# A change to a kernel

A Trainium2 kernel in raw Bass. Each change is traced through the code before it is run; then its result is given, and at the end why.

## The inputs

From the reference program:

~~~python
D_MODEL = 1024
BATCH = 1
SEQ = 512
DEPTH = 2
GRID_W = 64
CTX_LEN = 256
D_MIX = D_MODEL
HEAD_DIM = 64
POOL_GROUPS = 4
POOL_WINDOWS = (2, 4, 8, 16)
POOL_DIM = D_MIX // 4
POOL_GROUP_DIM = POOL_DIM // POOL_GROUPS
NA_HEADS = (D_MIX - POOL_DIM) // 2 // HEAD_DIM
NA_DIM = NA_HEADS * HEAD_DIM
NA_KH = 8
NA_KW = 16
RET_HEADS = (D_MIX - POOL_DIM - NA_DIM) // HEAD_DIM
RET_DIM = RET_HEADS * HEAD_DIM
RET_CHUNK = 128
D_FF = 2816
CONV_W = 3
ROPE_BASE = 10000.0
ROT_QUARTER = HEAD_DIM // 4
EPS = 1e-6
NEG_INF = -1e30
IN_SIZES = (POOL_DIM, NA_DIM, NA_DIM, NA_DIM, RET_DIM, RET_DIM, RET_DIM, RET_DIM)
IN_DIM = sum(IN_SIZES)
SPLIT_POINTS = tuple(int(s) for s in np.cumsum(IN_SIZES)[:-1])
DEPTH_2 = 1
MEM_TOKENS = 256
MLA_HEADS = 8
MLA_NOPE = 64
MLA_ROPE = 32
MLA_V = 64
MLA_Q_RANK = 256
MLA_KV_RANK = 128
Q_BLOCK = 128
HY_WIDTH = D_MODEL - MLA_HEADS * MLA_V
HY_ORDER = 2
HY_DIRS = 2
HY_BANDS = 16
HY_EMB = 1 + 2 * HY_BANDS
HY_FFN = 64
HY_TARGET = 1e-2
OFF_Q = 0
def setup_inputs(seed=0):
    out = dict(first_inputs(seed))
    for name, value in second_inputs(seed + 1).items():
        if name != "x":
            out[name + "_2"] = value
    return out
def setup_inputs(seed=0):
    import zlib
    import numpy as np
    out = dict(_drawn_inputs(seed))
    spreads = {}
    factors = {'norm1_g': 3.088,
     'na_rpb': 8.0,
     'ret_gn_g': 7.065,
     'norm2_g': 2.959,
     'conv_b': 2.903,
     'q_norm_g_2': 3.444,
     'hy_freq_2': 5.769,
     'attn_out_g_2': 3.779,
     'hy_out_g_2': 3.539,
     'cross_norm_g_2': 8.0,
     'mem_norm_g_2': 8.0,
     'ffn_norm_g_2': 2.827,
     'b_route_group_2': 23.953,
     'b_route_expert_2': 14.23,
     'final_norm_g_2': 7.795}
    for name, (base, spread) in spreads.items():
        noise = np.random.default_rng([zlib.crc32(name.encode()), seed]).standard_normal(out[name].shape)
        drawn = base * np.exp(spread * noise) if base else spread * noise
        out[name] = __import__('jax').numpy.asarray(drawn.astype(out[name].dtype))
    for name, factor in factors.items():
        out[name] = (out[name] * factor).astype(out[name].dtype)
    return out
~~~

## The kernel

This version passes the check below. Parts that the changes do not touch are left out, as marked.

~~~python
import contextlib
import dataclasses
import math
import numpy as np
import concourse.bass as bass
from concourse import mybir
from concourse.alu_op_type import AluOpType as ALU
F32 = mybir.dt.float32
F32R = mybir.dt.float32r
ACT = mybir.ActivationFunctionType
AX = mybir.AxisListType.X
P = 128
D = 1024
KT = D // P
S = 512
CTX = 256
T = S + CTX
DEPTH = 2
# ... lines 19 to 21 left out
HEAD = 64
# ... lines 23 to 27 left out
STRIP = 2048
RING = 3
# ... lines 30 to 37 left out
MOD_FIRST = 2 * D // 256
MOD_STRIPS = DEPTH * 6 * D // 256
MOD_CONTEXT, MOD_SECOND = 24, 32
# ... lines 41 to 43 left out
CONVOLVED_AHEAD = 10
POOL, NAQ, NAK, RQ, RK, GATE, NAV, RV, NPX = 0, 2, 5, 8, 11, 14, 17, 20, 23
MIXED = (0, 1, 2, 3, 4, 8, 9, 10)
MQ, MKV, MKR, HY = 0, 2, 3, 4
def strip_plan():
    plan = []
    r = np.arange
    off = np.cumsum([0, 256, 384, 384, 384, 384, 384, 384, 384])
    feature = np.concatenate([r(off[i], off[i + 1]) for i in (0, 1, 2, 4, 5, 7, 3, 6)])
    modulation = [(("w_mod", l), r(D), r(c, c + 256)) for l in range(DEPTH) for c in range(0, 6 * D, 256)]
# ... lines 54 to 60 stand in the diff
            plan.append((("w_up", l), r(D), np.concatenate([r(m * P, m * P + P), D_FF + r(m * P, m * P + P)])))
        for c in range(0, D, P):
            for half in range(2):
                plan.append((("w_down", l), r(half * 1408, half * 1408 + 1408), r(c, c + P)))
    plan.append((("w_in_2", 0), r(D), r(0, 256)))
    plan.append((("w_in_2", 0), r(D), r(256, 416)))
    for c in range(0, 1536, 256):
        plan.append((("w_in_2", 0), r(D), 416 + r(c, c + 256)))
    plan.append((("w_uq_2", 0), r(256), r(768)))
    nope = np.concatenate([h * 128 + r(64) for h in range(MLA_HEADS)])
    plan.append((("w_ukv_2", 0), r(128), np.concatenate([nope, nope + 64])))
# ... lines 72 to 80 left out
WIDTH = [len(rows) // P * len(cols) for _, rows, cols in PLAN]
# ... lines 82 to 85 left out
class Columns:
    def __init__(self):
        self.at, self.n = {}, 0
    def add(self, name, count):
        self.at[name] = self.n
# ... lines 91 to 160 left out
        first = q < 80
# ... lines 162 to 202 left out
def pack_bias(rpb):
    out = np.empty((DEPTH, 3, 4, 2, P, 256), np.float32)
    for i in range(4):
# ... lines 206 to 213 left out
        out[:, :, i] = picked.reshape(DEPTH, 3, 2, P, 256)
    return out.transpose(0, 1, 2, 4, 3, 5).reshape(DEPTH * 12, P, 512)
def lay_out(x):
    x = {k: np.asarray(v) for k, v in x.items()}
    out = dict(constants())
    stream = np.zeros((STRIPS, P, STRIP), np.float32)
    for i, ((name, l), rows, cols) in enumerate(PLAN):
# ... lines 221 to 226 stand in the diff
    experts[:, :, 2 * STRIP:] = x["w_down_2"][0].reshape(EXPERTS, 2, P, D).transpose(0, 2, 1, 3).reshape(EXPERTS, P, STRIP)
    out["experts"] = experts
    out["last_gain"] = np.broadcast_to(x["final_norm_g_2"], (P, D))
# ... lines 230 to 232 left out
    out["tokens"] = np.concatenate([x["x"][0].T.reshape(KT, P, S), x["ctx"][0].T.reshape(KT, P, CTX)], axis=2).transpose(1, 0, 2)
    out["memory"] = x["mem_2"][0].T.reshape(KT, P, 256).transpose(1, 0, 2)
    route = np.concatenate([x["w_route_group_2"][0], x["w_route_expert_2"][0]], axis=1)
    out["route"] = np.zeros((P, KT, 64), np.float32)
    out["route"][:, :, 0:36] = route.reshape(KT, P, 36).transpose(1, 0, 2)
# ... lines 238 to 241 left out
class Signal:
    def __init__(self, nc, name):
        self.sem = nc.alloc_semaphore(name)
        self.base = self.n = 0
    def up(self, by=1):
        self.n += by
        return self.sem
    def at(self, k):
        return self.base + k
# ... lines 251 to 255 left out
def settle(engine, instruction, signal):
    instruction.then_inc(signal.up(), 1)
    engine.wait_ge(signal.sem, signal.now())
class Unit:
    def __init__(self, need, weight, tiles, partitions, width, rows=None, first=0, onto=False, carry=False):
        self.need, self.weight, self.tiles, self.rows, self.onto, self.carry = need, weight, tiles, rows, onto, carry
        self.partitions, self.width, self.first = partitions, width, first
        self.pieces = [(a, b) for a, b in ((first, min(first + width, 512)), (512, first + width)) if a < b]
class Deferred:
    def __init__(self, b, l, which, need_ctx, squares, rstd, rooms):
        self.b, self.l, self.which = b, l, which
        self.first = 0 if need_ctx else CTX
        self.width = T if need_ctx else S
        self.squares, self.rstd = tiles_in(self.width, squares)[0:4], rstd[:, 0:self.width]
        self.rooms = rooms
        self.segments = [(0, S, CTX - self.first, 0)] + ([(S, T, 0, 1)] if need_ctx else [])
        self.area, self.offset = b.ps[:, 3072:4096], self.first
        shift = 0 if which == 0 else 3 * KT
        self.shift = lambda k: b.mods[:, l, :, shift + k]
    def high(self, act, k):
        room = self.rooms[k][1]
        for a, z, to, s in self.segments:
            act.activation(self.b.rounded(room[:, to:to + z - a]), self.b.h[:, k, a:z], ACT.Identity,
                           scale=self.b.gains[:, self.l, s, self.which, k:k + 1])
# ... lines 280 to 282 left out
        for a, z, to, s in self.segments:
# ... lines 284 to 287 left out
    def square(self, act, k):
        squared, added = self.b.sig("squared"), self.b.sig("squares_added")
# ... lines 290 to 292 left out
        act.activation(dst, self.b.h[:, k, 0:self.width], ACT.Square).then_inc(squared.up(), 1)
    def add_squares(self, dve):
        squared, added = self.b.sig("squared"), self.b.sig("squares_added")
        total = self.squares[0]
        for k in range(1, KT):
            dve.wait_ge(squared.sem, squared.at(k + 1))
# ... lines 299 to 306 left out
    def on_scalar(self, act):
        for k in range(KT):
            self.square(act, k)
        self.root(act, self.area)
    def on_vector(self, dve):
        self.add_squares(dve)
        self.invert(dve)
# ... lines 314 to 319 left out
    def root(self, act, area):
        summed, rooted = self.b.sig("summed"), self.b.sig("rooted")
        act.wait_ge(summed.sem, summed.at(1))
        act.activation(self.rstd, area[:, 0:self.width], ACT.Sqrt, scale=1.0 / D, bias=EPS).then_inc(rooted.up(), 1)
    def invert(self, dve):
        rooted, vstep = self.b.sig("rooted"), self.b.sig("vector_step")
# ... lines 326 to 341 left out
class FilterFeatures:
    def __init__(self, b):
        self.b = b
        self.h = tiles_in(S, b.big[:, 16384:17408])
        b.features = self.h[1]
        self.steps = b.h[0:64, 0:2, S:T]
        self.done, self.ready, self.sined = b.sig("features_done"), b.sig("reduced"), b.sig("sined")
    def on_tensor(self, pe, i):
        b = self.b
        if i == 2:
            pe.wait_ge(b.hyena_landed, 64)
            pe.matmul(b.bank(1)[0:64, :], b.v("w1", 0, 64)[0:33, :], b.work[0:33, 10240:10240 + S], start=True, stop=True).then_inc(self.done.up(), 1)
        if i == 5:
            pe.wait_ge(self.sined.sem, self.sined.at(1))
            pe.matmul(b.bank(3)[0:64, :], b.v("w2", 0, 64)[0:64, :], self.h[0][0:64, :], start=True, stop=True).then_inc(self.done.up(), 1)
    def on_vector(self, dve, i):
        b, vstep = self.b, self.b.sig("vector_step")
        if i == 0:
            dve.memset(self.h[1][64:65, :], 1.0)
        if i in (2, 5):
            n = i // 5
            value = self.h[n][0:64, :]
            dve.wait_ge(self.done.sem, self.done.at(n + 1))
            settle(dve, dve.tensor_scalar(value, b.bank(1 + 2 * n)[0:64, :], b.v("hy_f", n)[0:64, :], b.v("hy_f", 2 + n)[0:64, :], ALU.add, ALU.mult), vstep)
            b.sine(dve, value.rearrange("p (a c) -> p a c", a=2), self.steps, vstep).then_inc(self.ready.up(), 1)
    def on_scalar(self, act, i):
        b = self.b
        if i == 2:
            act.wait_ge(b.hyena_landed, 64)
            decay = b.work[:, 8192:10240]
            act.activation(decay, decay, ACT.Abs)
        if i in (3, 6):
            n = i // 6
            act.wait_ge(self.ready.sem, self.ready.at(n + 1))
            act.activation(self.h[n][0:64, :], self.h[n][0:64, :], ACT.Sin).then_inc(self.sined.up(), 1)
class PairNorm:
    offset = 0
    def __init__(self, b, rooms, totals, passing, rstd, first_rstd):
        self.b, self.rooms, self.totals, self.passing, self.rstd, self.first_rstd = b, rooms, totals, passing, rstd, first_rstd
        self.areas = [b.bank(6), b.bank(7)]
# ... lines 382 to 389 left out
    def on_scalar(self, act):
        b = self.b
        squared, added, varied, rooted = b.sig("squared"), b.sig("squares_added"), b.sig("varied"), b.sig("rooted")
        for n in range(2 * KT):
            k, which = divmod(n, 2)
            if n >= 4:
                act.wait_ge(added.sem, added.at(n - 3))
            dst = self.totals[which] if k == 0 else self.passing[which]
            act.activation(dst, b.x[:, k, :], ACT.Square, scale=b.v("final_g", k) if which else 1.0).then_inc(squared.up(), 1)
        for which, root in ((1, self.rstd), (0, self.first_rstd)):
            act.wait_ge(varied.sem, varied.at(2))
            act.activation(root, root, ACT.Sqrt).then_inc(rooted.up(), 1)
# ... lines 402 to 410 left out
    def on_vector(self, dve):
        b = self.b
        squared, added, varied, rooted, vstep = b.sig("squared"), b.sig("squares_added"), b.sig("varied"), b.sig("rooted"), b.sig("vector_step")
        for n in range(2, 2 * KT):
            k, which = divmod(n, 2)
            dve.wait_ge(squared.sem, squared.at(n + 1))
            if n >= 4:
                dve.wait_ge(added.sem, added.at(n - 3))
            total = self.totals[which]
            dve.tensor_tensor(total, total, self.passing[which], ALU.add).then_inc(added.up(), 1)
        dve.wait_ge(b.sig("summed").sem, b.sig("summed").at(1))
        settle(dve, dve.tensor_scalar(self.first_rstd, self.areas[0], 1.0 / D, EPS, ALU.mult, ALU.add), varied)
        settle(dve, dve.tensor_scalar(self.rstd, self.first_rstd, EPS, None, ALU.mult), vstep)
        settle(dve, dve.scalar_tensor_tensor(out=self.rstd, in0=self.areas[1], scalar=1.0 / D, in1=self.rstd, op0=ALU.mult, op1=ALU.add), varied)
        dve.wait_ge(rooted.sem, rooted.at(1))
        settle(dve, dve.reciprocal(self.rstd, self.rstd), vstep)
# ... lines 427 to 430 left out
class OutputNorm:
    offset = 0
    def __init__(self, b, rooms, root):
        self.b, self.rooms, self.root = b, rooms, root
# ... lines 435 to 447 left out
    def on_scalar(self, act):
        pass
    def on_vector(self, dve):
        pass
    def before(self, pe, i):
        pass
class MemoryNorm:
    offset = 0
    def __init__(self, b, rooms, memory, squares, rstd, token_rstd):
        self.b, self.rooms, self.memory, self.squares, self.rstd, self.token_rstd = b, rooms, memory, squares, rstd, token_rstd
        self.areas = [b.bank(7, 256), b.bank(6)]
        self.token_area = b.bank(7)[:, 256:258]
# ... lines 460 to 464 left out
        return act.activation(self.b.rounded(self.rooms[k][1]), value, ACT.Identity, scale=gain)
# ... lines 466 to 480 left out
    def on_scalar(self, act):
        b = self.b
        act.wait_ge(b.sig("summed").sem, b.sig("summed").at(1))
        for root, area in ((self.rstd[0], self.areas[0]), (self.token_rstd, self.token_area), (self.rstd[1], self.areas[1])):
            act.activation(root, area, ACT.Sqrt, scale=1.0 / D, bias=EPS).then_inc(b.sig("rooted").up(), 1)
    def on_vector(self, dve):
        b = self.b
        for n, root in enumerate((self.rstd[0], self.token_rstd)):
            dve.wait_ge(b.sig("rooted").sem, b.sig("rooted").at(n + 1))
            settle(dve, dve.reciprocal(root, root), b.sig("vector_step"))
# ... lines 491 to 501 left out
class ModulationProducts:
    def __init__(self, b, first, count, bank, partial, resident=None):
        self.b, self.first, self.count, self.partial, self.resident = b, first, count, partial, resident
        assert count <= 16
        self.partial_ps = bank[:, 0:256]
        self.sums_ps = b.bank(2, 256) if resident else bank[:, 256:512]
        self.copied, self.summed = b.sig("partial_copied"), b.sig("partial_summed")
    def products(self, pe, n):
        b = self.b
        if self.resident:
            strip, landed = self.resident[n]
            pe.wait_ge(landed, 16)
        else:
            strip = b.strip(pe, len(b.freed_at))
        at = 2 * n
# ... lines 517 to 526 left out
    def copy(self, act):
        act.wait_ge(self.b.done.sem, self.end)
        act.activation(self.partial, self.partial_ps, ACT.Copy).then_inc(self.copied.up(), 1)
# ... lines 530 to 534 left out
    def finish(self, dve):
        b, vstep = self.b, self.b.sig("vector_step")
        dve.wait_ge(self.summed.sem, self.summed.at(1))
        ps = self.sums_ps[:, 0:64].rearrange("p (t n s) -> p n t s", t=2, s=2)
        pairs = lambda a: a.rearrange("p (n t) -> p n t", t=2)
        for l in range(DEPTH):
            a = max(2 * self.first, l * 48)
            z = min(2 * (self.first + self.count), (l + 1) * 48)
            for s in range(2):
                if a < z:
                    settle(dve, dve.tensor_tensor(pairs(b.mods[:, l, s, a - l * 48:z - l * 48]), ps[:, a // 2 - self.first:z // 2 - self.first, :, s],
                                                  pairs(b.v(("b_mod", l), a - l * 48, z - a)), ALU.add), vstep)
                for which, name, m in ((0, "norm1_g", 1), (1, "norm2_g", 4)):
# ... lines 548 to 553 stand in the diff
        self.signals = {}
        self.twins = {}
        def alloc(name, cols, twin=False):
            at = (nc.sbuf_base + 31) // 32 * 32
            area = nc.alloc_sbuf_tensor(name, [P, cols], F32)[:, :]
# ... lines 559 to 562 left out
        self.h = alloc("h", KT * T).rearrange("p (k t) -> p k t", k=KT)
        self.xn = alloc("xn", KT * (T + 2), twin=True)
        self.big = alloc("big", 17664, twin=True)
# ... lines 566 to 569 left out
        self.mods = alloc("mods", DEPTH * 2 * 48).rearrange("p (l s m) -> p l s m", l=DEPTH, s=2)
        self.gains = alloc("gains", DEPTH * 2 * 2 * KT).rearrange("p (l s n k) -> p l s n k", l=DEPTH, s=2, n=2)
        self.small = alloc("small", 128)
        self.work = alloc("work", 10872, twin=True)
        self.ps = nc.alloc_psum_tensor("ps", [P, 4096], F32)[:, :]
        self.ident = self.base[:, 0:P]
        self.ones = self.base[:, P:2 * P]
# ... lines 577 to 585 left out
        self.cond = self.work[:, 10376:10872].rearrange("p (k s) -> p k s", k=KT)
        self.cond_kept = self.small[:, 104:120].rearrange("p (k s) -> p k s", k=KT)
# ... lines 588 to 593 left out
        self.landed = [nc.alloc_semaphore(f"strip_landed_{i}") for i in range(RING)]
        self.done = self.sig("product_done")
        self.joined = None
    def sig(self, name):
        if name not in self.signals:
            self.signals[name] = Signal(self.nc, name)
        return self.signals[name]
# ... lines 601 to 615 left out
    def v(self, name, i=0, n=1):
        a = VEC[name] + i
        return self.vec[:, a:a + n]
    def bank(self, b, width=512, rows=P, first=0):
        return self.ps[first:first + rows, b * 512:b * 512 + width]
# ... lines 621 to 627 stand in the diff
                sp.wait_ge(self.done.sem, self.freed_at[i - RING])
# ... lines 629 to 634 stand in the diff
        a = (i % RING) * STRIP
        return self.ring[:, a:a + WIDTH[i]]
    def rounded(self, area):
        return self.twins[area.tensor.name][:, area.offset:area.offset + area.shape[1]]
# ... lines 639 to 642 left out
    def split_ahead(self, count, first=None):
        views = []
        first = len(self.freed_at) if first is None else first
# ... lines 646 to 650 left out
    def high_ahead(self, act, views):
        strip_high = self.sig("strip_high")
        for n, value, high in views:
            self.split_high(act, self.strip(act, n), high).then_inc(strip_high.up(), 1)
# ... lines 655 to 667 left out
    def strips_freed(self, count):
        self.freed_at += [self.done.now()] * count
    def load(self, items):
        landed = self.sig("inputs_landed")
        with self.stage() as block:
            @block.scalar
            def _(act):
                for dst, src in items:
                    act.dma_start(dst, src).then_inc(landed.up(16), 16)
                act.wait_ge(landed.sem, landed.now())
# ... lines 678 to 684 stand in the diff
        strip_high, strip_low = self.sig("strip_high"), self.sig("strip_low")
        slots = 8 // banks_each
        ahead, self.ahead = self.ahead, 0
        last_unit = {s: i for i, u in enumerate(units) for s in u.need}
# ... lines 689 to 691 left out
        total = strips + following_strip
        offset = deferred.offset if deferred else 0
# ... lines 694 to 720 left out
        with self.stage() as block:
            @block.tensor
            def _(pe):
                seen_strips, seen_tiles = 0, 0
                self.keep_multiplying(pe, self.bank(7), waiting[0])
                for i, u in enumerate(units):
# ... lines 727 to 734 left out
                    for j, tile in enumerate(u.tiles):
# ... lines 736 to 742 left out
                        if tile >= seen_tiles:
                            seen_tiles = tile + 1
                            if seen_tiles > tiles_ahead:
                                pe.wait_ge(tile_low.sem, tile_low.at(seen_tiles - tiles_ahead))
# ... lines 747 to 757 left out
                if waiting[1]:
                    oldest = len(units) - slots
                    pe.wait_ge(taken.sem, taken.at(evicted[oldest]))
                    self.keep_multiplying(pe, self.bank(oldest % slots * banks_each), waiting[1])
            @block.sync
# ... lines 763 to 769 stand in the diff
                block.gpsimd(gpsimd)
            @block.vector
            def _(dve):
                def take(i):
                    if not units[i].carry:
                        dve.wait_ge(done.sem, ends[i])
                        finish(dve, i, place(i)).then_inc(taken.up(), 1)
                    if after:
                        after(dve, i)
                    if beside:
# ... lines 780 to 789 left out
                def split_tile(k):
# ... lines 791 to 793 left out
                    (deferred.low(dve, k) if deferred else self.split_low(dve, *sources[k])).then_inc(tile_low.up(), 1)
                split_order(split_strip, split_tile, lambda: deferred.on_vector(dve), take)
            @block.scalar
            def _(act):
                def split_strip(s):
                    if s >= 2:
                        act.wait_ge(done.sem, self.freed_at[first + s - 2])
                    strip = self.strip(act, first + s)
# ... lines 802 to 807 left out
                def split_tile(k):
                    if release:
                        release(act, k)
                    (deferred.high(act, k) if deferred else self.split_high(act, *sources[k])).then_inc(tile_high.up(), 1)
# ... lines 812 to 820 left out
    def attention(self, heads, nq, width, depth, q, k, v, outs, scale, tmp, modulation=None, prefetch=None, ahead=0, normed_pairs=None, paired=None,
# ... lines 822 to 826 left out
        vstep = self.sig("vector_step")
        n_out = len(outs(0))
        units = heads * nq
# ... lines 830 to 839 left out
        squared, summed = self.sig("squared"), self.sig("summed")
# ... lines 841 to 853 left out
        with self.stage() as block:
            @block.tensor
            def _(pe):
                def sum_pair(p):
                    pe.wait_ge(squared.sem, squared.at(p + 1))
                    pe.matmul(self.bank(5), self.ones, normed_pairs.areas[p % 2], start=p == 0, stop=p == heads // 2 - 1).then_inc(summed.up(), 1)
# ... lines 860 to 921 left out
            def _(dve):
                def top(u):
# ... lines 924 to 926 left out
                    dve.tensor_scalar(stat[:, 1, b:b + 1], stat[:, 0, b:b + 1], -scale, None, ALU.mult).then_inc(tk.up(), 1)
# ... lines 928 to 961 left out
            def _(act):
# ... lines 963 to 969 left out
                def copy(u):
                    act.wait_ge(turned.sem, turned.at(u + 1))
                    if u >= 4:
                        act.wait_ge(valued.sem, valued.at((u - 4) // group + 1))
                    act.activation(pt[u % 4], tpsum[u % len(tpsum)].rearrange("p (k q) -> p k q", k=nk), ACT.Copy).then_inc(copied.up(), 1)
                def square_pair(p):
# ... lines 976 to 978 left out
                    act.activation(normed_pairs.areas[p % 2], normed_pairs.tiles(p), ACT.Square).then_inc(squared.up(), 1)
                for u in range(3):
                    exponentials(u)
                for u in range(units):
# ... lines 983 to 987 left out
                    if u in piece_at:
                        n, value, high = strip_pieces[piece_at[u]]
                        act.wait_ge(self.landed[n % RING], 16 * (n // RING + 1))
# ... lines 991 to 1002 left out
    def start(self):
        landed, done = self.sig("inputs_landed"), self.sig("conditioned")
        zeroed = self.sig("zeroed")
        self.first_modulation = [(self.big[:, i * STRIP:(i + 1) * STRIP], self.nc.alloc_semaphore(f"first_modulation_landed_{i}")) for i in range(MOD_FIRST)]
        with self.stage() as block:
# ... lines 1008 to 1016 left out
            def _(act):
                for dst, src in ((self.vec, self.t["vectors"]), (self.base, self.t["base"])):
                    act.dma_start(dst, src).then_inc(landed.up(16), 16)
                act.wait_ge(landed.sem, landed.now())
                act.wait_ge(zeroed.sem, zeroed.at(1))
                act.activation(self.cond_kept, self.v("c", 0, 16).rearrange("p (k s) -> p k s", s=2), ACT.Silu)
                act.activation(self.cond[:, :, 30:32], self.v("c", 0, 16).rearrange("p (k s) -> p k s", s=2), ACT.Silu).then_inc(done.up(), 1)
                act.wait_ge(done.sem, done.now())
            @block.vector
            def _(dve):
                dve.memset(self.cond, 0.0).then_inc(zeroed.up(), 1)
    def modulation(self):
        work = ModulationProducts(self, 0, MOD_FIRST, self.bank(0), self.work[:, 0:256], self.first_modulation)
# ... lines 1030 to 1046 left out
    def input_projection(self, l, need_ctx):
        px = self.big[:, 0:NPX * T].rearrange("p (n t) -> p n t", n=NPX)
        self.px = px
        w = self.work
        rooms = list(zip(tiles_in(T + 2, w[:, 0:KT * (T + 2)]), tiles_in(T + 2, self.xn)))
        deferred = Deferred(self, l, 0, True, w[:, 6160:9232], w[:, 9232:10000], rooms)
        whole = [need_ctx or NAK <= m < RQ or RK <= m < GATE or NAV <= m for m in range(NPX)]
        units = [Unit([m // 2], halves(m), range(KT), P, T + 2 if whole[m] else S + 2, first=0 if whole[m] else CTX) for m in range(NPX)]
        bias = self.small[:, 0:2 * NPX].rearrange("p (m s) -> p m s", s=2)
        def finish(dve, m, ps):
# ... lines 1057 to 1075 left out
        def pool_windows(pool):
            pool.wait_ge(self.sig("summed").sem, self.sig("summed").at(1))
            pool.wait_ge(self.edges_landed, 16)
            for n in range(2):
# ... lines 1080 to 1086 stand in the diff
    def windows(self, pool, n, areas, need_ctx):
        px, step = self.px, self.sig("pool_step")
        padded, sums = areas[0], areas[1:]
        runs = [(0, S, EDGE), (S, T, EDGE + S + EDGE)] if need_ctx else [(0, S, EDGE)]
        width = runs[-1][2] + runs[-1][1] - runs[-1][0] + EDGE
        settle(pool, pool.memset(padded[:, 0:width], 0.0), step)
        for a, b, o in runs:
            settle(pool, pool.tensor_copy(padded[:, o:o + b - a], px[:, n, a:b]), step)
        lo, hi = 1, width
        settle(pool, pool.tensor_tensor(sums[0][:, 1:width], padded[:, 0:width - 1], padded[:, 1:width], ALU.add), step)
        for level in range(2 + 2 * n):
            dst = sums[level % 2]
            if level > 0:
                src, half = sums[(level + 1) % 2], 2 ** (level - 1)
# ... lines 1101 to 1111 left out
    def neighbourhood(self, l, need_ctx):
        px = self.px
# ... lines 1114 to 1119 left out
        centring, centred = self.xn[:, 5760:5888], self.sig("centred")
        values_turned, values_copied, table_landed = self.sig("values_turned"), self.sig("values_copied"), self.sig("table_landed")
        turning = [self.bank(2 + n, 384) for n in range(4)]
        exchange = self.xn[:, 5888:6016]
# ... lines 1124 to 1132 stand in the diff
        vstep, zeroed = self.sig("vector_step"), self.sig("zeroed")
        units, ahead = 12, 4
        bias_in = [self.sig(f"bias_landed_{i}") for i in range(ahead)]
        pbuf = [a.rearrange("p (e k) -> p e k", e=2) for a in tiles_in(1024, w[:, 0:3072], self.high[0][:, 0:1024])]
# ... lines 1137 to 1141 left out
        half = [slice(0, 64), slice(64, 128)]
# ... lines 1143 to 1148 left out
        with self.stage() as block:
            @block.tensor
            def _(pe):
# ... lines 1152 to 1180 left out
                def turn_values(n):
                    tile, a = value_tiles[n]
                    if n in (0, 9):
                        pe.wait_ge(shifted.sem, shifted.at(tile + 3 - NPX))
# ... lines 1185 to 1188 left out
                    for p in range(3):
                        part = turning[n % 4][:, p * P:(p + 1) * P]
# ... lines 1191 to 1195 left out
                def exchange_rows(i):
                    n = 15 + i
                    pe.wait_ge(values_copied.sem, values_copied.at(n - 3))
                    pe.matmul(self.bank(2 + n % 4), exchange, px[:, RQ + i, 0:S], start=True, stop=True).then_inc(values_turned.up(), 1)
# ... lines 1200 to 1206 left out
                pe.wait_ge(shifted.sem, shifted.at(GATE - NPX))
# ... lines 1208 to 1214 left out
                pe.wait_ge(centred.sem, centred.at(1))
                for n in range(9, 15):
                    turn_values(n)
# ... lines 1218 to 1225 stand in the diff
                    if u >= units - 2:
                        mix_pool(u - units + 2)
                    for n in share[u][0:2]:
                        modulation.products(pe, n)
                    turn(u)
                    for n in share[u][2:]:
                        modulation.products(pe, n)
                    if u >= 1:
                        values(u - 1)
                if modulation:
# ... lines 1236 to 1257 left out
            def _(dve):
# ... lines 1259 to 1276 left out
                def rotate(step):
                    i, part = divmod(step, 3)
# ... lines 1279 to 1281 left out
                    elif part == 1:
# ... lines 1283 to 1286 left out
                dve.wait_ge(zeroed.sem, zeroed.at(0))
                for u in range(2):
                    top(u)
                swapped = lambda a: a.rearrange("p (b e c) -> p b e c", e=2, c=16)
# ... lines 1291 to 1299 stand in the diff
                    for ready in range(2 if u == 0 else u + 3, min(u + 4, units)):
                        top(ready)
                    if u == 2:
                        dve.wait_ge(table_landed.sem, table_landed.at(16))
# ... lines 1304 to 1318 left out
            def _(act):
# ... lines 1320 to 1332 left out
                def copy_values(n):
# ... lines 1334 to 1336 left out
                    else:
                        act.activation(px[:, NAV + n - 15, 0:S], self.bank(2 + n % 4), ACT.Copy).then_inc(values_copied.up(), 1)
                for u in range(3):
                    for n in range((0, 5, 9)[u], (5, 9, 21)[u]):
                        copy_values(n)
                    exponentials(u)
                for u in range(units):
# ... lines 1344 to 1350 stand in the diff
        def rows(h):
            return slice(64 * (h % 2), 64 * (h % 2) + 64)
        def arrive(pe, area, n):
            if area == "scores" and n < 2:
# ... lines 1355 to 1363 left out
        self.attention(
# ... lines 1365 to 1369 left out
            scale=HEAD ** -0.5, tmp=self.work, prefetch=self.load_ramp,
            modulation=ModulationProducts(self, MOD_CONTEXT, MOD_SECOND - MOD_CONTEXT, self.bank(5), self.work[:, 9216:9472]),
# ... lines 1372 to 1374 left out
    def retention(self, l, need_ctx):
        px, vr = self.px, self.vr
        w = self.work
        at = [0]
# ... lines 1379 to 1389 left out
        at[0] = 1560
# ... lines 1391 to 1399 left out
        landed, vstep = self.sig("inputs_landed"), self.sig("vector_step")
# ... lines 1401 to 1403 left out
        weighed, valued, stored = self.sig("weighed"), self.sig("valued"), self.sig("stored")
        squared, varied, logged, rooted, gated = self.sig("squared"), self.sig("varied"), self.sig("logged"), self.sig("rooted"), self.sig("gated")
# ... lines 1406 to 1417 left out
        with self.stage() as block:
            @block.tensor
            def _(pe):
# ... lines 1421 to 1440 left out
                def scores(p):
                    if p == 0:
                        pe.wait_ge(decayed.sem, decayed.at(12))
                    else:
                        pe.wait_ge(weighed.sem, weighed.at(2 * p))
# ... lines 1446 to 1452 left out
                def values(p):
                    pe.wait_ge(weighed.sem, weighed.at(2 * (p + 1)))
# ... lines 1455 to 1477 left out
                def variances(p):
                    pe.wait_ge(squared.sem, squared.at(p + 1))
                    if p == 1:
                        pe.wait_ge(logged.sem, logged.at(1))
                    else:
                        pe.wait_ge(weighed.sem, weighed.at(6))
# ... lines 1484 to 1626 left out
    def output_projection(self, src, segments, residual, prefetch=None, add=None, gpsimd=None, next_sources=None, tiles_ahead=0, rooms=None, after=None, waiting=(1, 2)):
        width = segments[-1][1]
        units = [Unit([m // 2], halves(m), range(KT), P, width) for m in range(KT)]
# ... lines 1630 to 1637 left out
        def finish(eng, i, ps):
# ... lines 1639 to 1645 left out
        self.project(units, 4, finish, banks_each=2, prefetch=prefetch, add=add, gpsimd=gpsimd, after=after,
                     following_strip=bool(next_sources), following_halves=bool(next_sources), tiles_ahead=tiles_ahead, waiting=waiting,
                     sources=[(src(k)[:, 0:width], room) for k, room in zip(range(KT), rooms or tiles_in(width, self.work))])
# ... lines 1649 to 1655 left out
        rooms = list(zip(lows, tiles_in(width + 2, self.xn)))[0:KT]
        return Deferred(self, l, 1, need_ctx, self.work[:, 3088:6176], self.big[:, FT * width:FT * width + width], rooms)
    def ffn_up(self, l, need_ctx, deferred):
# ... lines 1659 to 1671 left out
        silued, zeroed, vstep, gated = self.sig("silued"), self.sig("zeroed"), self.sig("vector_step"), self.sig("gated")
        tile_low = self.sig("tile_low")
# ... lines 1674 to 1677 left out
        first = len(self.freed_at)
# ... lines 1679 to 1715 left out
        with self.stage() as block:
# ... lines 1717 to 1755 left out
            def _(act):
# ... lines 1757 to 1773 left out
                for i, c in halves_of:
# ... lines 1775 to 1791 left out
                    if (i, c) == (last, 0):
# ... lines 1793 to 1795 left out
                        part = strip_parts[0] if need_ctx else slice(0, WIDTH[number])
# ... lines 1797 to 1801 left out
            def _(dve):
# ... lines 1803 to 1806 left out
                def evict(i, c):
                    ps = products[i % 2][c]
# ... lines 1809 to 1870 left out
        units = [Unit([2 * m, 2 * m + 1], lambda w, j: w[j // 11].rearrange("p (k c) -> p k c", k=FT // 2)[:, j % 11, :], range(FT), P, width)
                 for m in range(KT)]
# ... lines 1873 to 1878 left out
        sources, tiles_ahead = self.down_sources(l, width)
# ... lines 1880 to 1902 left out
        def loads(sp):
            sp.wait_ge(left.done, left.all_done)
            sp.wait_ge(left.last_gated, left.last_all_gated)
            self.load_hyena_inputs(sp)
# ... lines 1907 to 1932 left out
        settle(eng, eng.scalar_tensor_tensor(out=arg, in0=k, scalar=-two_pi_hi, in1=arg, op0=ALU.mult, op1=ALU.add), vstep)
        settle(eng, eng.scalar_tensor_tensor(out=arg, in0=k, scalar=-two_pi_lo, in1=arg, op0=ALU.mult, op1=ALU.add), vstep)
# ... lines 1935 to 1938 left out
        for dst, src in ((w[:, 10240:10240 + S + 5], self.t["hyena"]), (w[0:65, 6144:8192], self.t["filter"]), (w[:, 8192:10240], self.t["decay"]),
                         (w[:, 0:6144], self.t["dft"])):
# ... lines 1941 to 1951 left out
        done, vstep = self.sig("product_done"), self.sig("vector_step")
# ... lines 1953 to 1955 left out
        units = [(o, t, d) for o in range(2) for t in range(4) for d in range(2)]
# ... lines 1957 to 2047 left out
        units = []
# ... lines 2049 to 2055 left out
        rooms = [self.xn[:, a:a + S] for a in (4096, 5120, 5632)]
# ... lines 2057 to 2071 left out
        self.project(units, 8, finish, sources=norm.rooms, deferred=norm, tiles_ahead=PAIRED_AHEAD, add=add, after=after, waiting=(0, 1),
                     add_from=HY)
    def convolve_centre(self, act, i, out):
        src, weight, bias = self.p2[:, HY + i, :], self.v("hy_cw", 12 + i), self.v("hy_cb", i)
# ... lines 2076 to 2078 left out
        src, before, after = self.p2[:, HY + i, :], self.v("hy_cw", i), self.v("hy_cw", 24 + i)
        dve.scalar_tensor_tensor(out=c[:, 1:256], in0=src[:, 0:255], scalar=before, in1=c[:, 1:256], op0=ALU.mult, op1=ALU.add)
        settle(dve, dve.scalar_tensor_tensor(out=c[:, 256:512], in0=src[:, 255:511][:, ::-1], scalar=before, in1=c[:, 256:512],
                                             op0=ALU.mult, op1=ALU.add), self.sig("vector_step"))
# ... lines 2083 to 2087 left out
        rooms = [(w[:, 6144 + k * S:6144 + (k + 1) * S], xn[:, k, :]) for k in range(KT)]
# ... lines 2089 to 2098 left out
        done, vstep, conv, turned = self.sig("product_done"), self.sig("vector_step"), self.sig("convolved"), self.sig("turned")
        copied, centre, skip_in = self.sig("copied"), self.sig("centred"), self.sig("inputs_landed")
        squared, summed = self.sig("squared"), self.sig("summed")
# ... lines 2102 to 2232 left out
        squared, rooted, normed = self.sig("squared"), self.sig("rooted"), self.sig("normalised")
# ... lines 2234 to 2281 left out
        first, self.ahead = len(self.freed_at), 0
# ... lines 2283 to 2287 left out
        units = [(kind, h) for h in range(MLA_HEADS) for kind in "qk"] + [("v", t) for t in range(4)]
# ... lines 2289 to 2378 left out
    def load_memory(self, sp):
        self.memory, self.memory_landed = self.bigs(0, KT, 256), self.nc.alloc_semaphore("memory_landed")
# ... lines 2381 to 2384 left out
        units = [Unit([m // 4], half_strip(m), range(4), P, S, carry=True) for m in range(KT)]
        units += [Unit([2 + m // 4], half_strip(m), range(4, 8), P, S, onto=True) for m in range(KT)]
        rooms = list(zip([mix[:, k, :] for k in (4, 5, 6, 7, 0, 1, 2, 3)], self.hyena_high() + tiles_in(S, w[:, 0:4 * S])))
# ... lines 2388 to 2390 left out
        squared, added = self.sig("squared"), self.sig("squares_added")
# ... lines 2392 to 2752 left out
    def __init__(self, b):
        self.b = b
        self.rows = b.big[:, 8192:16384].rearrange("p (e t c) -> p e t c", e=2, t=4)
        self.y = b.xn[:, 0:4 * D].rearrange("p (t c) -> p t c", t=4)
        self.squares = [b.big[:, i * D:(i + 1) * D] for i in range(2)]
        self.total, self.root = b.small[:, 0:4], b.small[:, 4:8]
        self.paired, self.spread, self.summed, self.squared = b.sig("rows_added"), b.sig("valued"), b.sig("summed"), b.sig("squared")
        self.rooted, self.inverted, self.normalised, self.out_stored = b.sig("rooted"), b.sig("vector_step"), b.sig("normalised"), b.sig("outputs_stored")
# ... lines 2761 to 2806 left out
class DenseExperts:
    turns = EXPERTS // 2
    def __init__(self, b):
        self.b, nc = b, b.nc
        self.xn = b.xns(KT, S)
        big = b.big
        self.gu = [big[:, e * 6144:e * 6144 + 4096].rearrange("p (k c) -> p k c", k=KT) for e in range(2)]
        self.dn = [big[:, e * 6144 + 4096:(e + 1) * 6144].rearrange("p (k c) -> p k c", k=2) for e in range(2)]
        self.comb = [big[:, 12288 + i * S:12288 + (i + 1) * S] for i in range(2)]
        self.act_t = [big[:, 13312 + i * S:13312 + (i + 1) * S] for i in range(2)]
        self.hidden = [b.work[:, i * S:(i + 1) * S] for i in range(4)]
        self.gu_landed = [nc.alloc_semaphore(f"dense_gate_up_landed_{i}") for i in range(2)]
        self.dn_landed = [nc.alloc_semaphore(f"dense_down_landed_{i}") for i in range(2)]
        self.comb_landed = [nc.alloc_semaphore(f"combine_landed_{i}") for i in range(2)]
        self.cleared = b.sig("zeroed")
        self.rstd, self.comb_t = b.work[:, 2048:2560], b.work[:, 2560:3072]
        (self.summed, self.rooted, self.inverted, self.normed, self.comb_turned, self.comb_copied, self.comb_stored) = (
            nc.alloc_semaphore("dense_" + n) for n in ("summed", "rooted", "inverted", "normed", "combine_turned", "combine_copied", "combine_stored"))
        sparse = b.sparse
        self.up_done, self.silued, self.hidden_done, self.down_done = sparse.up_done, sparse.silued, sparse.hidden_done, sparse.down_done
        self.added, self.weighed = nc.alloc_semaphore("dense_added"), nc.alloc_semaphore("dense_silu_weighed")
# ... lines 2828 to 2935 left out
class SparseExperts:
    pairs = EXPERTS // 2
    def __init__(self, b):
# ... lines 2939 to 2950 left out
        self.gu_landed = [nc.alloc_semaphore(f"gate_up_landed_{i}") for i in range(6)]
        self.gu_rest_landed = [nc.alloc_semaphore(f"gate_up_rest_landed_{i}") for i in range(6)]
# ... lines 2953 to 2955 left out
        self.stored = [nc.alloc_semaphore(f"rows_stored_{i}") for i in range(2)]
# ... lines 2957 to 3114 left out
~~~

## The check

Each version is built for the chip and then run in the instruction-level simulator with its race detector on. The run must end, and the outputs must be finite and agree with the reference within bounds. A version can fail by a data race, a semaphore race, a deadlock, NaN or inf, wrong values, a read of memory that it has not written, or a refusal by the build. The simulator fills memory that was never written with NaN and refuses most reads of bytes that still belong to an earlier tile.

## Change 1, to the kernel above

~~~diff
--- before.py
+++ after.py
@@ -54,7 +54,7 @@
     for l in range(DEPTH):
         for c in range(0, NPX * P, 256):
             plan.append((("w_in", l), r(D), feature[c:c + 256]))
-        plan += modulation[MOD_FIRST:MOD_SECOND] if l == 0 else modulation[MOD_SECOND:]
+        plan += modulation[MOD_FIRST:MOD_SECOND] if l == 0 else []
         for c in range(0, D, 256):
             plan.append((("w_out", l), r(D), r(c, c + 256)))
         for m in range(FT):
@@ -221,6 +221,8 @@
         stream[i, :, :WIDTH[i]] = pack_strip(x[name][l], rows, cols)
     out["stream"] = stream
     out["first_modulation"] = np.stack([pack_strip(x["w_mod"][0], np.arange(D), np.arange(c, c + 256)) for c in range(0, 256 * MOD_FIRST, 256)])
+    late = x["w_mod"][1][:, MOD_SECOND * 256 - 6 * D:].reshape(2, 4, P, 8, 512)
+    out["late_modulation"] = late.transpose(3, 0, 2, 1, 4).reshape(2 * 8, P, STRIP)
     experts = np.empty((EXPERTS, P, 3 * STRIP), np.float32)
     both = np.concatenate([x[name][0].reshape(EXPERTS, KT, P, 256) for name in ("w_gate_2", "w_up_2")], axis=3)
     experts[:, :, :2 * STRIP] = both.transpose(0, 2, 1, 3).reshape(EXPERTS, P, 2 * STRIP)
@@ -548,6 +550,62 @@
                     if a <= l * 48 + m * KT < z:
                         dve.scalar_tensor_tensor(out=b.gains[:, l, s, which, :], in0=b.mods[:, l, s, m * KT:(m + 1) * KT],
                                                  scalar=1.0, in1=b.v((name, l), 0, KT), op0=ALU.add, op1=ALU.mult)
+class LateModulation:
+    first_unit, count = 2, 16
+    def __init__(self, b):
+        self.b, px = b, b.big[:, 0:NPX * T].rearrange("p (n t) -> p n t", n=NPX)
+        spare = lambda rows: px[:, rows, S:T]
+        self.rooms = [[spare(slice(0, 5)), spare(slice(8, 11))], [b.h[:, :, S:T]]]
+        self.tiles = [[spare(slice(0, 2)), spare(slice(2, 4)), spare(slice(4, 9, 4)), spare(slice(9, 11))],
+                      [b.h[:, 2 * j:2 * j + 2, S:T] for j in range(4)]]
+        self.totals = [b.work[:, 10000:10512].rearrange("p (a c) -> p a c", a=2), spare(slice(14, 16))]
+        self.sums_ps = b.ps[:, 4032:4064]
+        self.landed = [b.sig(f"bias_landed_{2 + i}") for i in range(2)]
+        self.weighed, self.totalled = b.sig("partial_copied"), b.sig("partial_summed")
+    def load(self, sp, q):
+        if q >= 2:
+            sp.wait_ge(self.weighed.sem, self.weighed.at(q - 1))
+        src = self.b.t["late_modulation"][q].rearrange("p (a c) -> p a c", c=256)
+        at = 0
+        for room in self.rooms[q % 2]:
+            n = room.shape[1]
+            sp.dma_start(room, src[:, at:at + n, :]).then_inc(self.landed[q % 2].up(16), 16)
+            at += n
+    def on_tensor(self, pe, i):
+        d = (i - self.first_unit - 3) // 2
+        if (i - self.first_unit) % 2 == 1 and 0 <= d < self.count // 2:
+            pe.wait_ge(self.weighed.sem, self.weighed.at(2 * d + 2))
+            for t in range(4):
+                mm = pe.matmul(self.sums_ps[:, 4 * d + t:4 * d + t + 1], self.totals[d % 2][:, t // 2, t % 2 * P:(t % 2 + 1) * P], self.b.ones[:, 0:1],
+                               start=True, stop=True)
+            mm.then_inc(self.totalled.up(), 1)
+    def on_vector(self, dve, i):
+        b, q = self.b, i - self.first_unit
+        vstep = b.sig("vector_step")
+        if 0 <= q < self.count:
+            d, part = divmod(q, 2)
+            total = self.totals[d % 2]
+            dve.wait_ge(self.landed[part].sem, self.landed[part].at(16 * (d + 1) * len(self.rooms[part])))
+            if part == 0 and d >= 2:
+                dve.wait_ge(self.totalled.sem, self.totalled.at(d - 1))
+            for j, tile in enumerate(self.tiles[part]):
+                scale = b.cond_kept[:, 4 * part + j, 0:1]
+                if (part, j) == (0, 0):
+                    ins = dve.tensor_scalar(total, tile, scale, None, ALU.mult)
+                else:
+                    ins = dve.scalar_tensor_tensor(out=total, in0=tile, scalar=scale, in1=total, op0=ALU.mult, op1=ALU.add)
+                if j < 3:
+                    settle(dve, ins, vstep)
+                else:
+                    settle(dve, ins, self.weighed)
+        if q == self.count + 1:
+            dve.wait_ge(self.totalled.sem, self.totalled.at(self.count // 2))
+            a = 2 * MOD_SECOND - 48
+            settle(dve, dve.tensor_tensor(b.mods[:, 1, 0, a:48], self.sums_ps, b.v(("b_mod", 1), a, 48 - a), ALU.add), vstep)
+            dve.scalar_tensor_tensor(out=b.gains[:, 1, 0, 1, :], in0=b.mods[:, 1, 0, 4 * KT:5 * KT], scalar=1.0, in1=b.v(("norm2_g", 1), 0, KT),
+                                     op0=ALU.add, op1=ALU.mult)
+    def on_scalar(self, act, i):
+        pass
 class Builder:
     def __init__(self, nc, t, out):
         self.nc, self.t, self.out = nc, t, out
@@ -621,7 +679,7 @@
     def keep_multiplying(self, pe, area, count):
         for _ in range(count):
             pe.matmul(area, self.ones, self.base[:, 0:area.shape[1]], start=True, stop=True)
-    def load_strips(self, sp, most=RING):
+    def load_strips(self, sp, most=RING, between=None):
         until = min(len(self.freed_at) + most, STRIPS)
         for i in range(self.issued, until):
             if i >= RING:
@@ -629,6 +687,8 @@
             slot = i % RING
             sp.dma_start(self.ring[:, slot * STRIP:slot * STRIP + WIDTH[i]],
                          self.t["stream"][i, :, 0:WIDTH[i]]).then_inc(self.landed[slot], 16)
+            if between:
+                between(i)
         self.issued = until
     def strip(self, pe, i):
         pe.wait_ge(self.landed[i % RING], 16 * (i // RING + 1))
@@ -678,7 +738,7 @@
         done, taken = self.done, self.sig("taken_by_vector")
     def project(self, units, strips, finish, sources, banks_each=1, prefetch=None, deferred=None, add=None, gpsimd=None,
                 early=None, following_strip=False, loads=None, following_halves=False, after=None, beside=None, tiles_ahead=0, waiting=(0, 0),
-                add_from=0, late=range(0), arrive=None, release=None):
+                add_from=0, late=range(0), arrive=None, release=None, between=None):
         first = len(self.freed_at)
         done, taken = self.done, self.sig("taken_by_vector")
         tile_high, tile_low = self.sig("tile_high"), self.sig("tile_low")
@@ -763,7 +823,7 @@
             def _(sp):
                 if loads:
                     loads(sp)
-                self.load_strips(sp)
+                self.load_strips(sp, between=(lambda i: between(sp, i - first)) if between else None)
                 if prefetch:
                     prefetch(sp)
             if gpsimd:
@@ -1080,7 +1140,18 @@
                 pool.wait_ge(shifted.sem, shifted.at(n + 1))
                 self.windows(pool, n, tiles_in(EDGE + S + EDGE + CTX + EDGE, w[:, 6160:6160 + 3 * 792]), need_ctx)
             pool.memset(self.bias_rooms[:, 2:4, :, 256:512], 0.0).then_inc(zeroed.up(), 1)
-        self.project(units, 12, finish, banks_each=2, sources=rooms, deferred=deferred, add=add, gpsimd=pool_windows, waiting=(2 if l else 0, 0))
+        late, squared = LateModulation(self) if l else None, self.sig("squared")
+        def loads(sp):
+            late.load(sp, 0)
+            sp.wait_ge(squared.sem, squared.at(KT))
+            sp.wait_ge(self.sig("tile_low").sem, self.sig("tile_low").at(KT))
+            late.load(sp, 1)
+        def between(sp, strip):
+            for q in (2 * strip - 4, 2 * strip - 3):
+                if 2 <= q < late.count:
+                    late.load(sp, q)
+        self.project(units, 12, finish, banks_each=2, sources=rooms, deferred=deferred, add=add, gpsimd=pool_windows, waiting=(2 if l else 0, 0),
+                     loads=loads if l else None, between=between if l else None, beside=late)
     def load_bias(self, queue, l, u):
         landed = self.sig(f"bias_landed_{u % 4}")
         queue.dma_start(self.bias_rooms[:, (u + 2) % 4, :, 0:256], self.t["bias"][12 * l + u].rearrange("p (e k) -> p e k", e=2)).then_inc(landed.up(16), 16)
@@ -1124,9 +1195,7 @@
         pool_runs = [(0, S), (S, T)] if need_ctx else [(0, S)]
         pool_evicted = self.sig("pool_evicted")
         pool_mixed, pooled = self.sig("pool_mixed"), [self.ps[:, 3072:4096], self.ps[:, 0:1024]]
-        first, end = (MOD_FIRST, MOD_CONTEXT) if l == 0 else (MOD_SECOND, MOD_STRIPS)
-        modulation = ModulationProducts(self, first, end - first, self.bank(5), w[:, 9216:9472])
-        conditioned = self.sig("conditioned")
+        modulation = ModulationProducts(self, MOD_FIRST, MOD_CONTEXT - MOD_FIRST, self.bank(5), w[:, 9216:9472]) if l == 0 else None
         scored, tk = self.sig("scored"), self.sig("max_taken")
         exped, inverted, normed = self.sig("exponentials"), self.sig("sums_inverted"), self.sig("normalised")
         turned, copied, valued, stored = self.sig("turned"), self.sig("turned_copied"), self.sig("valued"), self.sig("stored")
@@ -1218,8 +1287,6 @@
                 for i in range(6):
                     exchange_rows(i)
                 pe.wait_ge(values_copied.sem, values_copied.at(21))
-                if l > 0:
-                    pe.wait_ge(conditioned.sem, conditioned.at(1))
                 for u in range(units):
                     if u + 3 < units:
                         scores(u + 3)
@@ -1291,9 +1358,6 @@
                 for e in range(2):
                     dve.tensor_copy(swapped(exchange)[:, :, e, :], swapped(self.ident)[:, :, 1 - e, :])
                 dve.tensor_tensor(centring, self.ident, self.group, ALU.subtract).then_inc(centred.up(), 1)
-                if l > 0:
-                    settle(dve, dve.memset(self.cond, 0.0), vstep)
-                    dve.tensor_copy(self.cond[:, :, 30:32], self.cond_kept).then_inc(conditioned.up(), 1)
                 dve.wait_ge(zeroed.sem, zeroed.at(1))
                 for u in range(units):
                     invert(u)
@@ -1344,7 +1408,8 @@
                     copies(u)
                     if u + 3 < units:
                         exponentials(u + 3)
-                modulation.copy(act)
+                if modulation:
+                    modulation.copy(act)
     def context_attention(self):
         px, va = self.px, self.va
         copied, pool_evicted, stored, stepped = self.sig("turned_copied"), self.sig("pool_evicted"), self.sig("stored"), self.sig("vector_step")
~~~

### Trace

1. Hunks in order.
- `strip_plan`: layer 1 loses the 16 strips `modulation[32:48]`.
- `lay_out`: new DRAM tensor `late_modulation`, [16, 128, 2048].
- `LateModulation`: spare columns `S:T` of `px` rows and of `h`, `work[10000:10512]`, PSUM columns 4032:4064, signals `bias_landed_2/3`, `partial_copied`, `partial_summed`.
- `load_strips`, `project`: a `between` callback after each strip DMA.
- `input_projection`: `loads`, `between` and `beside=late` for layer 1.
- `neighbourhood`: `modulation` is None for layer 1; the `conditioned` wait, the `cond` refill and the unguarded `copy` go or are guarded.

2. Numbers. `MOD_FIRST` = 8, `MOD_SECOND` = 32, 24 strips per layer. The removed strips are columns 2048:6144 of `w_mod[1]`. The new slice starts at 8192 - 6144 = 2048, so it covers 4096 columns, viewed (2, 4, 128, 8, 512). After `transpose(3, 0, 2, 1, 4)`, block q = 2d + part holds k-tiles 4·part + j and columns 512d onward. In `load`, `(a c)` with c = 256 gives a = 8, two per j. Part 0 fills rows 0-4 and 8-10; the tiles read (0,1), (2,3), (4,8), (9,10). `slice(4, 9, 4)` gives 4 and 8. Part 1 is `h` rows 2j and 2j+1. The layout matches.

3. Result indices. `sums_ps[:, 4d + t]` is chunk 16 + 4d + t. With `a = 2 * 32 - 48` = 16, `mods[:, 1, 0, 16:48]` takes 32 columns. The matmul contracts partitions against `ones[:, 0:1]`, so each column's total lands on its own partition. Norm2's scale is `mods[4*KT:5*KT]`, as in `finish` with m = 4, and a `settle` stands before its read. Only s = 0 is filled. Layer 1's context stream ends in this projection, whose short units (`need_ctx` False) are rows 0-4, 8-10 and 14-16; norm1's chunks 0-15 come from strips 24-31, still in layer 0's `MOD_CONTEXT` group. The values agree.

4. Are the spare rooms free? `whole` is false for POOL, NAQ, RQ and GATE, and all borrowed rows lie in those sets. Their units have `first=CTX` and width 514, which is S plus padding; `windows` reads only `(0, S)`. The eviction body is left out. Load 0 goes out at stage entry into `big`, where the deferred norm keeps nothing: its rooms are `work` and `xn`, its squares `work[6160:9232]`, its rstd `[9232:10000]`.

5. Does load 1 overwrite `h` context columns still being read? `Deferred.high`, `square` and the low split read `h[:, k, S:T]`. SP waits `squared.at(KT)`, which covers the eight squares, and `tile_low.at(KT)`, which covers the DVE split of all eight tiles. Each low split needs its high part, so ScalarE's reads are behind it too. `tiles_ahead` is 0 here, so both counts do reach 8.

6. `work[10000:10512]` overlaps `cond`, 10376:10872, by 136 columns. Does something read `cond` afterwards? Its readers are modulation products, of layer 0 only now, and the late code reads `cond_kept` in `small[104:120]`; the projection's bias uses `small[0:46]`. Windows end at 6160 + 2376 = 8536. The removed refill served only the removed products.

7. Loads by hand. `landed[0]` gets two DMAs per block: 32 at q = 0, 64 at q = 2; `landed[1]` gets 16, 32. The waits are `16*(d+1)*len(rooms)`: 32 and 16 first, 128 and 64 at d = 3, 256 and 128 at d = 7. The Trainium skill's DMA page says an intermediate value does not tell which bytes have landed, but here each wait is for the full sum, and block q+2 is issued only after `weighed.at(q+1)`, so no later DMA can fill an earlier count. Names 2 and 3 have no other increment in this projection's printed code; `pool_windows` issues no bias load.

8. Are all 16 blocks loaded? The earlier stage leaves strips up to `first + 2` issued, by `len(freed_at) + RING`. Strip 3 gives q = 2, 3; strip 6 gives 8, 9; strip 9 gives 14, 15; strip 10 gives 16, which is rejected. With loads 0 and 1, each is issued once.

9. Could SP block a strip that DVE needs for progress? Strip s is issued after q = 2s - 5, which waits `weighed` 2s - 6, that is take(2s - 5). Strip 4 waits for take(3) and feeds units 8 and 9; strip 8 waits for take(11) and feeds 16 and 17. ScalarE's split of strip s itself needs strip s - 2 freed, by unit 2s - 3. `split_order` is left out; a split placed after that unit's turn leaves no cycle. SP's early `tile_low` wait needs only strips already in the ring.

10. DVE and PE cross waits. PE at i = 5 (d = 0) waits `weighed` 2, from q = 1 in take(3). DVE at q = 4, take(6), waits `totalled` 1, from i = 5. In the middle, q = 8 in take(10) waits `totalled` 3, from i = 9. Last, PE at i = 19 waits `weighed` 16 from take(17), and DVE in take(19) waits `totalled` 8 from i = 19. All point backwards or to the same unit with its PE side independent.

11. PSUM bank 7 holds columns 3584:4096. Units 3, 7, 11, 15 and 19 use its columns 0:258, ending at 3842; the norm's sums end at 3840. So 4032:4064 shares no bytes with these. The Trainium skill's PSUM page says `first_mm` clears bits over the whole bank and that PE writing while DVE reads one bank collides. Could the sums cut an accumulation, or meet an eviction? For i = 5 the `weighed` 2 wait follows `finish` of unit 3 on DVE; i = 9 waits 6, behind take(7); i = 13, take(11); i = 17, take(15). At i = 7, 11, 15 and 19 the unit itself owns bank 7. A call before that unit's matmuls finds the preceding owner evicted and no group open; a call after them could meet `finish` of the same unit. The call's position in the PE loop is left out. The three-unit delay, which puts take(i - 2) before each sum, closes every case of a call at the head.

12. Within this projection, the final read of `sums_ps` in take(19) is followed on PE only by units 20-22 on banks 0-5, and `waiting[1]` is 0, so no later write of this projection to bank 7 meets it. Clearing bits leaves data, so unit 19's start does not harm the sums.

13. `neighbourhood` with None: the PE tail already reads `if modulation:`, and the ScalarE copy is now guarded. `share` and the DVE tail are left out; no printed line dereferences None with an empty share. Strips follow `len(freed_at)`, so the shorter plan shifts evenly.

14. Weighing: no printed fault. The riskiest access is the tiny PE writes into bank 7 beside the evictions, closed by `pe.wait_ge(self.weighed.sem, self.weighed.at(2 * d + 2))` for a call at the unit's head. The remaining doubt is that hidden position and the hidden None handling. The forecast is that it passes.

Verdict before the run: it passes the check (chance of passing: 70 in 100).

### Result

The version read memory that it had not written, or went out of bounds.

~~~text
RuntimeError: Attempt to read data for sbuf tensor mods (id: 15) accessed memory that's partially uninitialized
~~~

## Trying a fix

The message says that a read of `mods` covers bytes partly never written; it names no instruction. `LateModulation.on_vector` writes only `mods[:, 1, 0, 16:48]`. The removed products also wrote `mods[:, 1, 1, 16:48]`, because `ModulationProducts.finish` loops over both values of `s`. `Deferred` still takes `b.mods[:, l, :, shift + k]`, both streams, with `shift` = `3 * KT` for the second norm. In layer 1 that is chunks 24 to 31: stream 0 is written, stream 1 is not. `output_projection` likely reads it first, through a left-out line. The cut in `strip_plan` to `else []`, with a replacement for `s` = 0 only, set it off. A repair can define the other stream's columns. Zeroing them beside the late sums keeps the pair view and its users intact; `gains` is read by segment, so it needs nothing.

~~~diff
--- before.py
+++ after.py
@@ -602,4 +602,5 @@
             dve.wait_ge(self.totalled.sem, self.totalled.at(self.count // 2))
             a = 2 * MOD_SECOND - 48
+            settle(dve, dve.memset(b.mods[:, 1, 1, a:48], 0.0), vstep)
             settle(dve, dve.tensor_tensor(b.mods[:, 1, 0, a:48], self.sums_ps, b.v(("b_mod", 1), a, 48 - a), ALU.add), vstep)
             dve.scalar_tensor_tensor(out=b.gains[:, 1, 0, 1, :], in0=b.mods[:, 1, 0, 4 * KT:5 * KT], scalar=1.0, in1=b.v(("norm2_g", 1), 0, KT),
~~~

All 96 columns of layer 1 in `mods` are now written before the second norm, so the pair read is defined. Zero is finite, and the context stream is no longer used there, so its bias column should reach no output. The `memset` touches no chunk read by the running norm, and `settle` completes it. What remains is a left-out reader of `gains` for stream 1, or a race hidden behind this stop. A pass is likelier than not. Chance of passing: 80 in 100.

The patched version passed the check.

The run bears out that the unwritten columns `mods[:, 1, 1, 16:48]`, 32 of the 192 in `mods`, stopped the simulated run; the patched version was not run on a chip. The patch cures that read with zeros in place of the true context modulation and keeps the late path. `output_projection` as first reader was not tested; it is a guess at left-out lines. "`gains` is read by segment" rests on the printed `high` alone. Narrowing `self.shift` is another place.

## Why change 1 failed

The rule is the check's: a version can fail by a read of memory that it has not written, whether or not the value reaches an output. Before the change the loop `for s in range(2)` in `finish` kept it. The repaired run agreed with the reference within bounds, so the context column seems not to matter there. Whether the unwritten bytes would do harm on a chip is not shown.

The trace in hindsight. Step 3 stopped short. "Only s = 0 is filled" is true, and the repaired run gives no ground against "The values agree" for the values that reach an output. But the step judged only by which results matter, and took an unneeded context column for an unread one. It named `finish` yet did not list the readers of what `finish` had written for s = 1.

`Deferred.__init__` prints the slice: `self.segments` drops s = 1 when `need_ctx` is false, but `self.shift` slices `:` over s on every path. The lines that call `self.shift` are left out. Step 14 then ranked bank 7 as the riskiest access and forecast a pass, although the missing write was already set down in step 3.

Step 4 also called the two columns beyond S "padding", which no printed line supports. `bias` keeps an `(m s)` pair with s = 2 for each unit, so those two columns more likely carry the shift operands of both s, which is a hint that s = 1 is read on every path.

To carry over. When a change replaces a producer and fills only part of what the old one wrote, search every remaining reader of that tensor for slices that still span the unfilled part, even where the value no longer affects the result.
